# Deeper expert-row ring, with the scan's decay buffers, the shared scratch and the DMA descriptor scratch resized to make room

A Trainium2 kernel in raw Bass, reviewed for correctness before it was run.

## The reference

~~~python
import math
import jax
import jax.numpy as jnp
from jax import lax
import numpy as np
D_MODEL = 1024
BATCH = 1
SEQ = 256
DEPTH = 2
POOL_WINDOWS = (2, 4, 8, 16)
POOL_GROUP_DIM = D_MODEL // 8
POOL_WIDTH = POOL_GROUP_DIM * len(POOL_WINDOWS)
ATTN_HEADS = 8
ATTN_HEAD_DIM = 64
ATTN_WIDTH = ATTN_HEADS * ATTN_HEAD_DIM
DILATED_BRANCHES = ((128, 1), (512, 4), (2048, 16))
ATTN_BLOCK = 128
EVEN_IN_WIDTH = POOL_WIDTH + 3 * ATTN_WIDTH
MIX_WIDTH = POOL_WIDTH + ATTN_WIDTH
SSM_EXPAND = 2
SSM_INNER = SSM_EXPAND * D_MODEL
SSM_HEAD_DIM = 64
SSM_HEADS = SSM_INNER // SSM_HEAD_DIM
SSM_GROUPS = 8
SSM_STATE = 128
SSM_CONV = 4
SSM_CHUNK = 128
SSM_CONV_DIM = SSM_INNER + 2 * SSM_GROUPS * SSM_STATE
SSM_IN_WIDTH = SSM_INNER + SSM_CONV_DIM + SSM_HEADS
PEER_HEADS = 8
PEER_N_KEYS = 128
PEER_N_EXPERTS = PEER_N_KEYS * PEER_N_KEYS
PEER_KEY_DIM = 256
PEER_HALF = PEER_KEY_DIM // 2
PEER_TOPK = 16
PEER_TOKEN_BLOCK = 128
PEER_V_SCALE = PEER_HEADS ** -0.5
N_EVEN = (DEPTH + 1) // 2
N_ODD = DEPTH // 2
EPS = 1e-6
kernel_name = 'hybrid_pool_dilattn_ssd_peer'
def rmsnorm(x, g):
    xf = x.astype(jnp.float32)
    y = xf * lax.rsqrt(jnp.mean(xf * xf, axis=-1, keepdims=True) + EPS)
    return (y * g.astype(jnp.float32)).astype(x.dtype)
def alibi_slopes(n):
    return 2.0 ** (-8.0 * jnp.arange(1, n + 1, dtype=jnp.float32) / n)
def causal_pool_mixer(a, pool_w, pool_scale):
    S = a.shape[1]
    af = a.astype(jnp.float32)
    csum = jnp.cumsum(af, axis=1)
    count = jnp.arange(1, S + 1, dtype=jnp.float32)[None, :, None]
    outs = []
    for i, w in enumerate(POOL_WINDOWS):
        sl = slice(i * POOL_GROUP_DIM, (i + 1) * POOL_GROUP_DIM)
        c = csum[..., sl]
        c_lag = jnp.pad(c, ((0, 0), (w, 0), (0, 0)))[:, :S]
        mean = (c - c_lag) / jnp.minimum(count, float(w))
        mixed = (mean - af[..., sl]).astype(a.dtype)
        outs.append(jnp.einsum('bsc,cd->bsd', mixed, pool_w[i]))
    return jnp.concatenate(outs, axis=-1) * pool_scale
def dilated_branch(q, k, v, window, dilation, slopes):
    Bsz, S, H, E = q.shape
    n_sub = window // dilation
    L = S // dilation
    nb = -(-L // ATTN_BLOCK)
    Lp = nb * ATTN_BLOCK
    def to_sub(t):
        t = t.reshape(Bsz, L, dilation, H, E).transpose(0, 2, 1, 3, 4)
        t = jnp.pad(t, ((0, 0), (0, 0), (0, Lp - L), (0, 0), (0, 0)))
        return t.reshape(Bsz, dilation, nb, ATTN_BLOCK, H, E)
    def with_prev(t):
        prev = jnp.pad(t, ((0, 0), (0, 0), (1, 0), (0, 0), (0, 0), (0, 0)))[:, :, :nb]
        return jnp.concatenate([prev, t], axis=3)
    qb = to_sub(q)
    kk = with_prev(to_sub(k))
    vv = with_prev(to_sub(v))
    s = jnp.einsum('brnqhe,brnkhe->brnhqk', qb, kk, preferred_element_type=jnp.float32)
    qi = jnp.arange(ATTN_BLOCK)[:, None]
    kj = jnp.arange(2 * ATTN_BLOCK)[None, :]
    dist = qi + ATTN_BLOCK - kj
    in_band = (dist >= 0) & (dist <= n_sub)
    has_prev = (jnp.arange(nb) > 0)[:, None, None] | (kj >= ATTN_BLOCK)[None]
    valid = in_band[None] & has_prev
    bias = -slopes[:, None, None] * (dist * dilation).astype(jnp.float32)[None]
    s = s * (ATTN_HEAD_DIM ** -0.5) + bias
    s = jnp.where(valid[:, None], s, -jnp.inf)
    m = jnp.max(s, axis=-1, keepdims=True)
    p = jnp.exp(s - m)
    l = jnp.sum(p, axis=-1, keepdims=True)
    o = jnp.einsum('brnhqk,brnkhe->brnhqe', p, vv.astype(jnp.float32)) / l
    lse = (m + jnp.log(l))[..., 0]
    o = o.transpose(0, 1, 2, 4, 3, 5).reshape(Bsz, dilation, Lp, H, E)[:, :, :L]
    o = o.transpose(0, 2, 1, 3, 4).reshape(Bsz, S, H, E)
    lse = lse.transpose(0, 1, 2, 4, 3).reshape(Bsz, dilation, Lp, H)[:, :, :L]
    lse = lse.transpose(0, 2, 1, 3).reshape(Bsz, S, H)
    return o, lse
def dilated_attention(qkv, q_gain, k_gain):
    Bsz, S, _ = qkv.shape
    q, k, v = jnp.split(qkv, 3, axis=-1)
    q = rmsnorm(q.reshape(Bsz, S, ATTN_HEADS, ATTN_HEAD_DIM), q_gain)
    k = rmsnorm(k.reshape(Bsz, S, ATTN_HEADS, ATTN_HEAD_DIM), k_gain)
    v = v.reshape(Bsz, S, ATTN_HEADS, ATTN_HEAD_DIM)
    slopes = alibi_slopes(ATTN_HEADS)
    outs, lses = [], []
    for window, dilation in DILATED_BRANCHES:
        o, lse = dilated_branch(q, k, v, window, dilation, slopes)
        outs.append(o)
        lses.append(lse)
    wts = jax.nn.softmax(jnp.stack(lses, axis=0), axis=0)
    o = wts[0][..., None] * outs[0] + wts[1][..., None] * outs[1] + wts[2][..., None] * outs[2]
    return o.reshape(Bsz, S, ATTN_WIDTH).astype(qkv.dtype)
def pool_attention_mixer(h, w_in, pool_w, pool_scale, q_gain, k_gain, w_out):
    proj = jnp.einsum('bsd,de->bse', h, w_in)
    a = causal_pool_mixer(proj[..., :POOL_WIDTH], pool_w, pool_scale).astype(h.dtype)
    o = dilated_attention(proj[..., POOL_WIDTH:], q_gain, k_gain)
    return jnp.einsum('bse,ed->bsd', jnp.concatenate([a, o], axis=-1), w_out)
def ssd_chunked_scan(x, dt, A, bm, cm):
    Bsz, S, H, P = x.shape
    G, N = bm.shape[2], bm.shape[3]
    R = H // G
    Q = SSM_CHUNK
    nc = S // Q
    xdt = (x.astype(jnp.float32) * dt[..., None]).reshape(Bsz, nc, Q, G, R, P)
    da = (dt * A).reshape(Bsz, nc, Q, G, R)
    bmc = bm.astype(jnp.float32).reshape(Bsz, nc, Q, G, N)
    cmc = cm.astype(jnp.float32).reshape(Bsz, nc, Q, G, N)
    xs = (jnp.moveaxis(xdt, 1, 0), jnp.moveaxis(da, 1, 0), jnp.moveaxis(bmc, 1, 0), jnp.moveaxis(cmc, 1, 0))
    causal = jnp.tril(jnp.ones((Q, Q), dtype=bool))[None, :, :, None, None]
    def step(state, inp):
        xdt_c, da_c, b_c, c_c = inp
        acum = jnp.cumsum(da_c, axis=1)
        seg = acum[:, :, None] - acum[:, None, :]
        decay = jnp.exp(jnp.where(causal, seg, -jnp.inf))
        cb = jnp.einsum('blgn,bsgn->blsg', c_c, b_c)
        y_diag = jnp.einsum('blsgr,bsgrp->blgrp', cb[..., None] * decay, xdt_c)
        y_off = jnp.einsum('blgn,bgrpn->blgrp', c_c, state) * jnp.exp(acum)[..., None]
        last = acum[:, -1]
        w_state = jnp.exp(last[:, None] - acum)
        new_state = state * jnp.exp(last)[..., None, None] + jnp.einsum(
            'bsgn,bsgrp->bgrpn', b_c, xdt_c * w_state[..., None])
        return new_state, y_diag + y_off
    init = jnp.zeros((Bsz, G, R, P, N), jnp.float32)
    _, ys = lax.scan(step, init, xs)
    return jnp.moveaxis(ys, 0, 1).reshape(Bsz, S, H, P)
def ssd_mixer(h, w_in, conv_w, conv_b, dt_bias, a_log, d_skip, gate_gain, w_out):
    Bsz, S, _ = h.shape
    proj = jnp.einsum('bsd,de->bse', h, w_in)
    z = proj[..., :SSM_INNER]
    xbc = proj[..., SSM_INNER:SSM_INNER + SSM_CONV_DIM]
    dt_raw = proj[..., SSM_INNER + SSM_CONV_DIM:]
    xbc = lax.conv_general_dilated(
        xbc, conv_w[:, None, :], window_strides=(1,), padding=[(SSM_CONV - 1, 0)],
        dimension_numbers=('NWC', 'WIO', 'NWC'), feature_group_count=SSM_CONV_DIM) + conv_b
    xbc = jax.nn.silu(xbc)
    xh = xbc[..., :SSM_INNER].reshape(Bsz, S, SSM_HEADS, SSM_HEAD_DIM)
    bm = xbc[..., SSM_INNER:SSM_INNER + SSM_GROUPS * SSM_STATE].reshape(Bsz, S, SSM_GROUPS, SSM_STATE)
    cm = xbc[..., SSM_INNER + SSM_GROUPS * SSM_STATE:].reshape(Bsz, S, SSM_GROUPS, SSM_STATE)
    dt = jax.nn.softplus(dt_raw.astype(jnp.float32) + dt_bias.astype(jnp.float32))
    A = -jnp.exp(a_log.astype(jnp.float32))
    y = ssd_chunked_scan(xh, dt, A, bm, cm)
    y = y + d_skip.astype(jnp.float32)[:, None] * xh.astype(jnp.float32)
    y = y.reshape(Bsz, S, SSM_INNER) * jax.nn.silu(z.astype(jnp.float32))
    y = rmsnorm(y.reshape(Bsz, S, SSM_GROUPS, SSM_INNER // SSM_GROUPS),
                gate_gain.reshape(SSM_GROUPS, SSM_INNER // SSM_GROUPS))
    y = y.reshape(Bsz, S, SSM_INNER).astype(h.dtype)
    return jnp.einsum('bse,ed->bsd', y, w_out)
def peer_ffn(h, w_q, sub_keys, expert_u, expert_v):
    Bsz, S, D = h.shape
    n = PEER_TOKEN_BLOCK
    hb = h.reshape((Bsz * S) // n, n, D)
    keys = sub_keys.astype(jnp.float32)
    def block(xb):
        q = jnp.einsum('nd,de->ne', xb, w_q).astype(jnp.float32).reshape(n, PEER_HEADS, 2, PEER_HALF)
        s = jnp.einsum('nhie,ike->nhik', q, keys)
        top_s, top_i = lax.top_k(s, PEER_TOPK)
        cand_s = (top_s[:, :, 0, :, None] + top_s[:, :, 1, None, :]).reshape(n, PEER_HEADS, PEER_TOPK * PEER_TOPK)
        cand_i = (top_i[:, :, 0, :, None] * PEER_N_KEYS + top_i[:, :, 1, None, :]).reshape(n, PEER_HEADS, PEER_TOPK * PEER_TOPK)
        best_s, best_pos = lax.top_k(cand_s, PEER_TOPK)
        idx = jnp.take_along_axis(cand_i, best_pos, axis=-1)
        gate = jax.nn.softmax(best_s, axis=-1)
        u = expert_u[idx]
        act = jax.nn.gelu(jnp.einsum('nhkd,nd->nhk', u, xb, preferred_element_type=jnp.float32), approximate=False)
        coef = (gate * act).astype(xb.dtype)
        return jnp.einsum('nhk,nhkd->nd', coef, expert_v[idx])
    return lax.map(block, hb).reshape(Bsz, S, D)
def setup_inputs(seed: int = 0) -> dict:
    key = jax.random.key(seed)
    ks = jax.random.split(key, 24)
    f32 = jnp.float32
    def nrm(k, shape, scale):
        return jax.random.normal(k, shape, f32) * scale
    x = nrm(ks[0], (BATCH, SEQ, D_MODEL), 1.0)
    attn_norm = 1.0 + nrm(ks[1], (DEPTH, D_MODEL), 0.1)
    ffn_norm = 1.0 + nrm(ks[2], (DEPTH, D_MODEL), 0.1)
    even_w_in = nrm(ks[3], (N_EVEN, D_MODEL, EVEN_IN_WIDTH), D_MODEL ** -0.5)
    pool_w = nrm(ks[4], (N_EVEN, len(POOL_WINDOWS), POOL_GROUP_DIM, POOL_GROUP_DIM), POOL_GROUP_DIM ** -0.5)
    pool_scale = 1.0 + nrm(ks[5], (N_EVEN, POOL_WIDTH), 0.1)
    q_gain = 1.0 + nrm(ks[6], (N_EVEN, ATTN_HEAD_DIM), 0.1)
    k_gain = 1.0 + nrm(ks[7], (N_EVEN, ATTN_HEAD_DIM), 0.1)
    even_w_out = nrm(ks[8], (N_EVEN, MIX_WIDTH, D_MODEL), MIX_WIDTH ** -0.5)
    ssm_w_in = nrm(ks[9], (N_ODD, D_MODEL, SSM_IN_WIDTH), D_MODEL ** -0.5)
    conv_w = nrm(ks[10], (N_ODD, SSM_CONV, SSM_CONV_DIM), SSM_CONV ** -0.5)
    conv_b = nrm(ks[11], (N_ODD, SSM_CONV_DIM), 0.02)
    dt0 = jnp.exp(jax.random.uniform(ks[12], (N_ODD, SSM_HEADS), f32, math.log(1e-3), math.log(1e-1)))
    dt_bias = dt0 + jnp.log(-jnp.expm1(-dt0))
    a_log = jnp.log(jax.random.uniform(ks[13], (N_ODD, SSM_HEADS), f32, 1.0, 16.0))
    d_skip = 1.0 + nrm(ks[14], (N_ODD, SSM_HEADS), 0.1)
    gate_gain = 1.0 + nrm(ks[15], (N_ODD, SSM_INNER), 0.1)
    ssm_w_out = nrm(ks[16], (N_ODD, SSM_INNER, D_MODEL), SSM_INNER ** -0.5)
    peer_w_q = nrm(ks[17], (DEPTH, D_MODEL, PEER_HEADS * PEER_KEY_DIM), D_MODEL ** -0.5)
    peer_sub_keys = nrm(ks[18], (DEPTH, 2, PEER_N_KEYS, PEER_HALF), PEER_HALF ** -0.5)
    peer_u = nrm(ks[19], (DEPTH, PEER_N_EXPERTS, D_MODEL), D_MODEL ** -0.5)
    peer_v = nrm(ks[20], (DEPTH, PEER_N_EXPERTS, D_MODEL), PEER_V_SCALE)
    return {'x': x, 'attn_norm': attn_norm, 'ffn_norm': ffn_norm, 'even_w_in': even_w_in,
            'pool_w': pool_w, 'pool_scale': pool_scale, 'q_gain': q_gain, 'k_gain': k_gain,
            'even_w_out': even_w_out, 'ssm_w_in': ssm_w_in, 'conv_w': conv_w, 'conv_b': conv_b,
            'dt_bias': dt_bias, 'a_log': a_log, 'd_skip': d_skip, 'gate_gain': gate_gain,
            'ssm_w_out': ssm_w_out, 'peer_w_q': peer_w_q, 'peer_sub_keys': peer_sub_keys,
            'peer_u': peer_u, 'peer_v': peer_v}
def reference(x, attn_norm, ffn_norm, even_w_in, pool_w, pool_scale, q_gain, k_gain, even_w_out,
              ssm_w_in, conv_w, conv_b, dt_bias, a_log, d_skip, gate_gain, ssm_w_out,
              peer_w_q, peer_sub_keys, peer_u, peer_v):
    h = x
    for layer in range(DEPTH):
        hn = rmsnorm(h, attn_norm[layer])
        i = layer // 2
        if layer % 2 == 0:
            mix = pool_attention_mixer(hn, even_w_in[i], pool_w[i], pool_scale[i], q_gain[i], k_gain[i], even_w_out[i])
        else:
            mix = ssd_mixer(hn, ssm_w_in[i], conv_w[i], conv_b[i], dt_bias[i], a_log[i], d_skip[i], gate_gain[i], ssm_w_out[i])
        h = h + mix.astype(h.dtype)
        ffn = peer_ffn(rmsnorm(h, ffn_norm[layer]), peer_w_q[layer], peer_sub_keys[layer], peer_u[layer], peer_v[layer])
        h = h + ffn.astype(h.dtype)
    return h
_drawn_inputs = setup_inputs
def setup_inputs(seed=0):
    import zlib
    import numpy as np
    out = dict(_drawn_inputs(seed))
    spreads = {}
    factors = {}
    for name, (base, spread) in spreads.items():
        noise = np.random.default_rng([zlib.crc32(name.encode()), seed]).standard_normal(out[name].shape)
        drawn = base * np.exp(spread * noise) if base else spread * noise
        out[name] = jnp.asarray(drawn.astype(out[name].dtype))
    for name, factor in factors.items():
        out[name] = (out[name] * factor).astype(out[name].dtype)
    return out
~~~

## The kernel before

This version passed the check below.

Parts that the change does not touch are left out, as marked.

~~~python
import math
from contextlib import ExitStack
import numpy as np
import concourse.bass as bass
from concourse import mybir
P = 128
D = 1024
KD = D // P
SEQ = 256
NBLK = SEQ // P
DEPTH = 2
POOL_WINDOWS = (2, 4, 8, 16)
NWIN = len(POOL_WINDOWS)
POOL_W = D // 8 * NWIN
HEADS, HD = 8, 64
AW = HEADS * HD
BRANCHES = ((128, 1), (512, 4), (2048, 16))
EPS = 1e-6
SH, SP_, SG, SN, TAPS = 32, 64, 8, 128, 4
SI = SH * SP_
DBUF = 3
BANKS = 2
HPG = SH // SG
GW = HPG * SP_
XBC = SI + 2 * SG * SN
XT = XBC // P
PH, NK, HALF, TOPK = 8, 128, 128, 16
M16 = 2 * PH
WHOLE = TOPK // 2
CAND = WHOLE * TOPK + TOPK - WHOLE
SLOTS = PH * TOPK
CW = 512
CH = KD * CW
NEG = -1.0e30
RING = 10
GROUP = 2
DIAGS = 2 * GROUP
BODY = TOPK
GROUPS = BODY // GROUP
STEPS = SLOTS // BODY
NWB = 2
L0_CHUNKS = 4 + 2 + 4
L1_CHUNKS = 8 + 4 + 4 + 4
CHUNKS = (L0_CHUNKS, L1_CHUNKS)
STAGED = RING // 2
def home_of(t):
    if t < NWB:
        return "wbuf", t
    if t < NWB + STAGED:
        return "ring", t - NWB
    return "wbuf", t - STAGED
T_IN0 = 3
T_ATT = T_IN0 + 14
T_OUT0 = T_ATT + 16
T_END0 = T_OUT0 + 8 + 1
T_IN1 = 5
T_CB = T_IN1 + 32 + 4
T_SCAN = T_CB + 6
T_YT = T_SCAN + 30
T_OUT1 = T_YT + 4
T_END1 = T_OUT1 + 16 + 1
T_END = (T_END0, T_END1)
T_Q, T_PART = 3, 4
T_QUERIES = T_Q + T_PART * PH
PHASES = DEPTH * NBLK
START = [0]
for _phase in range(PHASES):
    START.append(START[-1] + T_END[_phase // NBLK] + T_QUERIES)
EARLY_HEADS = 4
T_EARLY = T_END0 + T_Q + T_PART * EARLY_HEADS - 1
QUERIED_BY = 14
ASKED_BY = 121
HALF_P = P // 2
AHEAD = RING // GROUP
SIDE_SLOTS = (
    ((0, 0.5), (3, 1), (5, 2), (6, T_IN0), (32, T_IN0 + 16), (56, T_OUT0), (70, T_OUT0 + 8), (72, T_END0),
     (74, T_END0 + 1), (76, T_END0 + 2), (77, T_END0 + T_Q)),
    ((0, 0.5), (3, 1), (5, 2), (6, T_IN1 - 2), (9, T_IN1 - 1), (10, T_IN1), (40, T_IN1 + 32), (46, T_CB), (51, T_SCAN),
     (73, T_YT), (76, T_YT + 1), (77, T_YT + 2), (80, T_YT + 3), (81, T_OUT1), (93, T_OUT1 + 16), (94, T_END1),
     (96, T_END1 + 1), (98, T_END1 + 2), (99, T_END1 + T_Q)),
)
FIRST_SIDE = GROUP + 2
KNOTS = [(0, T_EARLY + 1), (QUERIED_BY - 1, START[1])]
for _phase in range(1, PHASES):
    _from = (_phase - 1) * SLOTS + (QUERIED_BY if _phase == 1 else FIRST_SIDE)
    for _slot, _tick in SIDE_SLOTS[_phase // NBLK]:
        KNOTS.append((_from + _slot, START[_phase] + _tick))
    KNOTS.append(((_phase - 1) * SLOTS + ASKED_BY, START[_phase + 1]))
    KNOTS.append((_phase * SLOTS, START[_phase + 1]))
ROUTE_PARTS = 4
ROUTE_LEAD, ROUTE_STEP = 20, 3
ROUTE_DUE = []
for _phase in range(PHASES):
    for _head in range(PH):
        for _part in range(ROUTE_PARTS):
            _due = _phase * SLOTS + _head * TOPK - ROUTE_LEAD + _part * ROUTE_STEP
            ROUTE_DUE.append(max(_due, _part) if _head else _due)
C_ID, C_TRI, C_STRI, C_IOTA = 0, P, 2 * P, 3 * P
C_FOLD = C_IOTA + TOPK
C_GAIN = C_FOLD + HALF_P
C_END = C_GAIN + DEPTH * KD
def shape_constants():
    c = np.zeros((P, C_END), np.float32)
    row, col = np.arange(P)[:, None], np.arange(P)[None, :]
    c[:, C_ID:C_ID + P] = row == col
    c[:, C_TRI:C_TRI + P] = row <= col
    c[:, C_STRI:C_STRI + P] = row > col
    c[:, C_IOTA:C_FOLD] = np.arange(TOPK)
    c[:, C_FOLD:C_GAIN] = row % HALF_P == np.arange(HALF_P)
    bands = np.zeros((P, 3, NWIN, P), np.float32)
    for n, w in enumerate(POOL_WINDOWS):
        lag = col - row
        first = ((lag >= 0) & (lag < w)) / np.minimum(col + 1, w) - (lag == 0)
        later = ((lag >= 0) & (lag < w)) / w - (lag == 0)
        before = ((lag + P >= 0) & (lag + P < w)) / w
        for k, band in enumerate((first, later, before)):
            bands[:, k, n] = band
    return c, bands.reshape(P, -1)
def attention_bias():
    dist = np.arange(P)[:, None] + P - np.arange(2 * P)[None, :]
    count = np.zeros((P, 2 * P))
    for window, dilation in BRANCHES:
        count += (dist >= 0) & (dist <= window) & (dist % dilation == 0)
    logs = np.where(count > 0, np.log(np.maximum(count, 1)), NEG)
    slopes = 2.0 ** (-8.0 * np.arange(1, HEADS + 1) / HEADS)
    bias = -slopes[None, :, None] * dist[:, None, :] + logs[:, None, :]
    return np.ascontiguousarray(bias.reshape(P, HEADS * 2 * P).astype(np.float32))
def build_trunk(nc, io):
    f32, u32 = mybir.dt.float32, mybir.dt.uint32
    ALU = mybir.AluOpType
    ACT = mybir.ActivationFunctionType
    AX = mybir.AxisListType.X
    ctx = ExitStack()
    with ctx:
        def sb(name, cols, dt=f32):
            return ctx.enter_context(nc.sbuf_tensor(name, [P, cols], dt))[:, :]
        def bank(name):
            return ctx.enter_context(nc.psum_tensor(name, [P, CW], f32))[:, :]
        sems = {}
        def sem(name):
            if name not in sems:
                sems[name] = ctx.enter_context(nc.semaphore(name))
            return sems[name]
        h = sb("h", NBLK * D).rearrange("p (b d) -> p b d", b=NBLK)
        hn = sb("hn", NBLK * D).rearrange("p (b d) -> p b d", b=NBLK)
        hnT = sb("hnT", KD * P).rearrange("p (k t) -> p k t", k=KD)
        gains = sb("gains", D)
        wbuf = sb("wbuf", NWB * CH).rearrange("p (n k c) -> p n k c", n=NWB, k=KD)
        ring = sb("ring", RING * 2 * D).rearrange("p (r d) -> p r d", r=RING)
        staged = ring.rearrange("p (n r) d -> p n (r d)", r=2)
        cst = sb("cst", C_END)
        keysT = sb("keysT", DEPTH * 2 * NK).rearrange("p (l i k) -> p l i k", l=DEPTH, i=2)
        rowc = sb("rowc", 2 * HD + 3 * SH)
        colc = sb("colc", NWIN + XT * TAPS + XT + 16)
        dtw = sb("dtw", KD * SH).rearrange("p (k c) -> p k c", k=KD)
        diag = sb("diag", DIAGS * HALF_P).rearrange("p (n c) -> p n c", c=HALF_P)
        dots = sb("dots", BODY)
        acts = sb("acts", BODY)
        coefs = sb("coefs", BODY)
        idx = sb("idx", NBLK * SLOTS, u32)
        gate = sb("gate", NBLK * SLOTS)
        stat = sb("stat", 128)
        norm_root = stat[:, 127:128]
        eA = sb("eA", SH)
        ident = cst[:, C_ID:C_ID + P]
        tri = cst[:, C_TRI:C_TRI + P]
        stri = cst[:, C_STRI:C_STRI + P]
        iota16 = cst[:, C_IOTA:C_IOTA + 16]
        folded = cst[:, C_FOLD:C_FOLD + HALF_P]
        mixer_gain = cst[:, C_GAIN:C_GAIN + DEPTH * KD].rearrange("p (l k) -> p l k", l=DEPTH)
        qk_gain = rowc[:, 0:2 * HD].rearrange("p (i e) -> p i e", i=2)
        dt_bias, a_log, d_skip = (rowc[:, 2 * HD + n * SH:2 * HD + (n + 1) * SH] for n in range(3))
        pool_scale = colc[:, 0:NWIN]
        taps = colc[:, NWIN:NWIN + XT * TAPS].rearrange("p (t j) -> p t j", j=TAPS)
        conv_b = colc[:, NWIN + XT * TAPS:NWIN + XT * TAPS + XT]
        gate_gain = colc[:, NWIN + XT * TAPS + XT:]
        SCRATCH = 12128
        scratch = sb("scratch", SCRATCH)
        class Carve:
            def __init__(self, start=0, end=SCRATCH):
                self.at, self.end = start, end
            def __call__(self, size, pattern=None, **dims):
                part = scratch[:, self.at:self.at + size]
                self.at += size
                assert self.at <= self.end, self.at
                return part.rearrange(pattern, **dims) if pattern else part
        cut = Carve()
        qk = cut(2 * AW, "p (i c) -> p i c", i=2)
        qT_att = cut(4 * P, "p (n t) -> p n t", n=4)
        probs = cut(2 * CW, "p (n c) -> p n c", n=2)
        qk_sq = probs[:, 0]
        probsT = (cut(CW), qk[:, 0])
        mixedT = cut(NWIN * P, "p (n c) -> p n c", c=P)
        mixT = cut(8 * P, "p (k t) -> p k t", k=8)
        bias_t = cut(HEADS * 2 * P, "p (h k) -> p h k", h=HEADS)
        bands = cut(3 * NWIN * P, "p (k n c) -> p k n c", k=3, n=NWIN)
        pool_w = cut(NWIN * P, "p (n c) -> p n c", c=P)
        pool_in = cut(NBLK * AW, "p (b c) -> p b c", b=NBLK)
        v_rows = cut(NBLK * AW, "p (b c) -> p b c", b=NBLK)
        kT = cut(4 * SEQ, "p (n t) -> p n t", n=4)
        cut = Carve()
        conv_in = cut(2 * 4 * (P + TAPS - 1), "p (n j t) -> p n j t", n=2, j=4)
        cut.at = 0
        xdtw = cut(SI)
        cut.at = 0
        decay = cut(DBUF * CW, "p (n r l) -> p n r l", n=DBUF, r=HPG)
        xT = cut(2 * CW, "p (n c) -> p n c", n=2)
        bcT = cut(2 * SG * P, "p (g t) -> p g t", g=2 * SG)
        x_rows = cut(SI)
        y = x_rows
        b_rows = cut(SG * SN)
        xdt = cut(SI)
        dtv = cut(8 * SH, "p (n c) -> p n c", n=8)
        y_tmp = b_rows[:, 0:GW]
        y_square = b_rows[:, GW:GW + CW]
        yT = bcT
        cb = bcT[:, 0:SG]
        state = cut(SG * GW, "p (g c) -> p g c", g=SG)
        carry = cut(XT * (TAPS - 1), "p (t c) -> p t c", t=XT)
        cut = Carve()
        odd_sums = cut(D)
        cut = Carve()
        qT = cut(M16 * P, "p (m t) -> p m t", m=M16)
        squares = cut(D)
        scores = sb("scores", M16 * NK).rearrange("p (m k) -> p m k", m=M16)
        cand = sb("cand", CAND)
        onehot = sb("onehot", 2 * TOPK * TOPK)
        top_s = sb("top_s", 2 * TOPK)
        top_i = sb("top_i", 2 * TOPK, u32)
        top_if = sb("top_if", 2 * TOPK)
        best = sb("best", TOPK)
        best_pos = sb("best_pos", TOPK, u32)
        pos_hi = sb("pos_hi", TOPK, u32)
        pos_lo = sb("pos_lo", TOPK, u32)
        pos_f = sb("pos_f", 3 * TOPK)
        picked = sb("picked", 2 * TOPK)
        expd = sb("expd", TOPK)
        acc = [[bank(f"acc{rows}{half}") for half in range(2)] for rows in range(2)]
        act_banks = [bank(f"act_bank{n}") for n in range(BANKS)]
        dve_banks = [bank(f"dve_bank{n}") for n in range(BANKS)]
        def gain_rows(layer):
            return io["gains"][layer:layer + 1].to_broadcast([P, D])
        block = ctx.enter_context(nc.Block())
        class Lane:
            def __init__(self, eng, own):
                self.eng, self.own, self.count, self.seen = eng, own, {}, {}
            def start(self, instruction, name=None):
                name = name or self.own
                self.count[name] = self.count.get(name, 0) + 1
                instruction.then_inc(sem(name), 1)
                return name, self.count[name]
            def after(self, started):
                self.eng.wait_ge(sem(started[0]), started[1])
            def __call__(self, instruction, name=None):
                self.after(self.start(instruction, name))
            def tell(self, name):
                self.eng.sem_inc(sem(name), 1)
            def need(self, name):
                self.seen[name] = self.seen.get(name, 0) + 1
                self.eng.wait_ge(sem(name), self.seen[name])
        class Emptier:
            def __init__(self, eng, kind, banks):
                self.eng, self.kind, self.banks, self.n = eng, kind, banks, 0
            def take(self):
                self.eng.wait_ge(sem(self.kind + "_full"), self.n + 1)
                self.n += 1
                return self.banks[(self.n - 1) % BANKS]
        class Side:
            def __init__(self, steps):
                self.steps, self.tick = steps, 0
            def upto(self, tick):
                while self.tick <= tick:
                    self.tick = next(self.steps, math.inf)
                return self
        def head_groups(b):
            per = 4 // (b + 1)
            return [list(range(odd + 2 * at, HEADS, 2))[:per] for at in range(0, HEADS // 2, per) for odd in (0, 1)]
        def pace(phase, n):
            return float(np.interp(phase * SLOTS + n, *zip(*KNOTS)))
        def routes_due(phase, n):
            return sum(due <= phase * SLOTS + n for due in ROUTE_DUE) - 1
        def one_after_another(side):
            for phase in range(PHASES):
                yield START[phase] + 0.5
                for tick in side(*divmod(phase, NBLK)):
                    yield START[phase] + tick
        def all_routes(route):
            for phase in range(PHASES):
                for hd in range(PH):
                    for part in route(*divmod(phase, NBLK), hd):
                        yield (phase * PH + hd) * ROUTE_PARTS + part
        @block.sync
        def _(sp):
            sp.dma_start(h[:, 0], io["x"][0:P]).then_inc(sem("x_loaded0"), 16)
            sp.dma_start(cst, io["consts"]).then_inc(sem("consts_loaded"), 16)
            t = first = 0
            for layer in range(DEPTH):
                for b in range(NBLK):
                    for c in range(CHUNKS[layer]):
                        kind, n = home_of(t)
                        w = io["weights"][first + c]
                        if kind == "ring":
                            sp.dma_start(staged[:, n], w).then_inc(sem(f"staged_in{n}"), 16)
                        else:
                            if n >= NWB:
                                sp.wait_ge(sem("chunks_free"), n - NWB + 1)
                            sp.dma_start(wbuf[:, n % NWB].rearrange("p k c -> p (k c)"), w
                                         ).then_inc(sem(f"chunk_in{n % NWB}"), 16)
                        t += 1
                first += CHUNKS[layer]
            for b in range(NBLK):
                sp.wait_ge(sem("out_ready"), b + 1)
                sp.dma_start(io["out"][b * P:(b + 1) * P, :], h[:, b]).then_inc(sem("stored"), 16)
            sp.wait_ge(sem("stored"), 16 * NBLK)
        @block.gpsimd
        def _(pool):
            pool.dma_start(rowc, io["rows"].to_broadcast([P, 2 * HD + 3 * SH])).then_inc(sem("rows_loaded"), 16)
            pool.wait_ge(sem("chunk_in1"), 16)
            pool.dma_start(gains, gain_rows(0)).then_inc(sem("gain_loaded0"), 16)
            pool.dma_start(bands, io["bands"].rearrange("p (k n c) -> p k n c", k=3, n=NWIN)).then_inc(sem("bands_loaded"), 16)
            pool.dma_start(pool_w, io["pool_w"].rearrange("n c d -> c n d")).then_inc(sem("pool_w_loaded"), 16)
            pool.dma_start(colc, io["cols"]).then_inc(sem("cols_loaded"), 16)
            pool.dma_start(bias_t, io["bias"].rearrange("p (h k) -> p h k", h=HEADS)).then_inc(sem("bias_loaded"), 16)
            pool.dma_start(keysT, io["keysT"].rearrange("l i e k -> e l i k")).then_inc(sem("keys_loaded"), 16)
            pool.dma_start(h[:, 1], io["x"][P:2 * P]).then_inc(sem("x_loaded1"), 16)
            pool.dma_start(dtw, io["dt_w"].rearrange("(k p) c -> p k c", p=P)).then_inc(sem("dtw_loaded"), 16)
            def gather(layer, n):
                if n % GROUP == 0:
                    for rows in range(2):
                        pool.wait_ge(sem(f"pairs_summed{rows}"), n // GROUP + 1)
                if n % TOPK == 0:
                    pool.wait_ge(sem("idx_ready"), n // TOPK + 1)
                if n < RING and n % 2 == 0:
                    pool.wait_ge(sem("staged_free"), n // 2 + 1)
                at = n % (NBLK * SLOTS)
                pool.sem_inc(sem("slot_opened"), 1)
                pool.indirect_dma_start(
                    ring[:, n % RING], None, io[f"experts{layer}"],
                    bass.IndirectOffsetOnAxis(idx[:, at:at + 1], 0),
                ).then_inc(sem(f"rows_in{n % RING}"), 16)
            for n in range(PHASES * SLOTS):
                gather(n // (NBLK * SLOTS), n)
        @block.tensor
        def _(pe):
            lane = Lane(pe, "pe_own")
            jobs = {"act": 0, "dve": 0}
            chunks = [0]
            def fill(kind):
                n = jobs[kind]
                if n >= BANKS:
                    pe.wait_ge(sem(kind + "_emptied"), n - BANKS + 1)
                jobs[kind] = n + 1
                return (act_banks if kind == "act" else dve_banks)[n % BANKS]
            def emptied(kind, number=None):
                pe.wait_ge(sem(kind + "_emptied"), number or jobs[kind])
            def next_chunk():
                kind, n = home_of(chunks[0])
# ... lines 358 to 395 left out
            def mixer0(b):
# ... lines 397 to 430 left out
                for n in range(NWIN):
# ... lines 432 to 434 left out
                    if b:
                        ins = pe.matmul(out[:, cols], pool_in[:, b - 1, cols], bands[:, 2, n],
                                        start=False, stop=True)
                ins.then_inc(sem("act_full"), 1)
                yield T_IN0 + 17
# ... lines 440 to 461 left out
                if b == 0:
                    done = [probs_transposes(0)]
                    emptied("dve", pooled)
                    w_out, out = [next_chunk()], [fill("dve")]
                    yield from row_products(out[0], mixT, w_out[0], last=False, tiles=range(NWIN))
                    done.append(probs_transposes(1))
                    for i in range(2):
                        mixed(i, done[i])
                    w_out.append(next_chunk())
                    out.append(fill("dve"))
                    yield from row_products(out[1], mixT, w_out[1], last=False, tiles=range(NWIN))
                    emptied("act")
                    for n in range(2):
                        ins = yield from row_products(out[n], mixT, w_out[n], first=False, tiles=range(NWIN, KD))
                        ins.then_inc(sem("dve_full"), 1)
                    pe.wait_ge(sem("dve_full"), jobs["dve"])
# ... lines 478 to 496 left out
            def mixer1(b):
# ... lines 498 to 552 left out
                def group_out(g):
                    lane.need("weights_ready")
                    out = fill("dve")
                    for r in range(HPG):
                        head = g * HPG + r
                        ins = pe.matmul(out[:, r * SP_:(r + 1) * SP_], decay[:, g % DBUF, r],
                                        xdt[:, head * SP_:(head + 1) * SP_], start=True, stop=True)
                    if b:
# ... lines 561 to 628 left out
            def side(layer, b):
                yield from (mixer1 if layer else mixer0)(b)
                yield from queries(layer, b, T_END[layer])
            def sum_pair(g, q, start=False, stop=False):
                pe.wait_ge(sem("diag_ready"), g * GROUPS + (q + 1))
                last = [None, None]
                for half in range(2):
                    for odd in range(GROUP):
                        n = q * GROUP + odd
                        slot = (g * BODY + n) % RING
                        for rows in range(2):
                            part = slice(rows * HALF_P, (rows + 1) * HALF_P)
# ... lines 641 to 665 left out
        def _(act):
# ... lines 667 to 712 left out
            def mixer1(b):
# ... lines 714 to 744 left out
                for g in range(SG):
                    yield T_SCAN + 3 * g + 2
                    lane.need("decay_args")
                    f(decay[:, g % DBUF], decay[:, g % DBUF], ACT.Exp)
                    lane.tell("decay_exp")
                    if g % 2:
# ... lines 751 to 827 left out
        def _(dve):
# ... lines 829 to 937 left out
            def mixer1(b):
# ... lines 939 to 1002 left out
                def decay_args(g):
                    out = banks_in.take()
                    for r in range(HPG):
                        head = g * HPG + r
                        done = lane.start(dve.tensor_scalar(
                            decay[:, g % DBUF, r], out[:, r * P:(r + 1) * P], dtv[:, 3, head:head + 1], 0.0,
                            ALU.subtract, ALU.min), "dve_emptied" if r == HPG - 1 else None)
                    lane.after(done)
# ... lines 1011 to 1026 left out
                for g in range(SG + 1):
# ... lines 1028 to 1034 left out
                    if g < SG:
                        lane.need("decay_exp")
                        tt(decay[:, g % DBUF], decay[:, g % DBUF], cb[:, g:g + 1].to_broadcast([P, HPG, P]))
                        lane.tell("weights_ready")
                    if g and g % 2 == 0:
# ... lines 1040 to 1050 left out
                for c in range(4):
                    yield T_YT + 1 + c // 2 * 2
                    tt(yT[:, 4 * c:4 * c + 4], banks_in.take().rearrange("p (k t) -> p k t", k=4),
                       gate_gain[:, 4 * c:4 * c + 4].unsqueeze(2).to_broadcast([P, 4, P]), name="dve_emptied")
                for n in range(2):
                    yield T_OUT1 + 8 * n + 8
                    add_to_stream(b, n, banks_in.take(), "dve_emptied")
            def top16(*rows):
                steps = [
                    lambda src, values, places: dve.max(values[:, 0:8], src),
                    lambda src, values, places: dve.max_index(places[:, 0:8], values[:, 0:8], src),
                    lambda src, values, places: dve.match_replace(src, values[:, 0:8], src, NEG),
                    lambda src, values, places: dve.max(values[:, 8:16], src),
                    lambda src, values, places: dve.max_index(places[:, 8:16], values[:, 8:16], src),
                ]
                started = [None] * len(rows)
                for step in steps:
                    for n, row in enumerate(rows):
                        if started[n]:
                            lane.after(started[n])
                        started[n] = lane.start(step(*row))
                lane.after(started[-1])
            def prepare(layer, b, base):
                yield base
                for half in range(layer ^ 1, 2):
                    with_gain(layer, b, half)
                mean_square(b, squares)
                lane(dve.tensor_copy(norm_root, stat[:, 32:33]))
                yield base + T_Q + 1
                lane.need("hn_transposed")
                ts(hn[:, b], hn[:, b], norm_root, None, ALU.mult)
                lane.tell("root_ready")
            def route(layer, b, hd):
                def candidates(hd):
                    first, second = top_s[:, 0:TOPK], top_s[:, TOPK:]
                    grid = cand[:, 0:WHOLE * TOPK].rearrange("p (a b) -> p a b", a=WHOLE)
                    lane.start(dve.tensor_tensor(grid, first[:, 0:WHOLE].unsqueeze(2).to_broadcast([P, WHOLE, TOPK]),
                                                 second.unsqueeze(1).to_broadcast([P, WHOLE, TOPK]), ALU.add))
                    ts(cand[:, WHOLE * TOPK:], first[:, WHOLE:], second[:, 0:1], None, ALU.add)
                    top16((cand, best, best_pos))
                def expert_numbers(hd):
                    row, place, beyond = (pos_f[:, n * TOPK:(n + 1) * TOPK] for n in range(3))
                    key = top_if.rearrange("p (i a) -> p i a", i=2)
                    started = [lane.start(dve.tensor_scalar(pos_hi, best_pos, 4, None, ALU.logical_shift_right)),
                               lane.start(dve.tensor_scalar(pos_lo, best_pos, 15, None, ALU.bitwise_and)),
                               lane.start(dve.tensor_copy(top_if, top_i))]
                    lane.after(started[0])
                    lane.start(dve.tensor_copy(row, pos_hi))
                    lane.after(started[1])
                    lane(dve.tensor_copy(place, pos_lo))
                    stt(beyond, row, float(WHOLE), place, ALU.is_ge, ALU.mult)
                    lane.start(dve.tensor_tensor(row, row, beyond, ALU.add))
                    tt(place, place, beyond, ALU.subtract)
                    hot = onehot.rearrange("p (i s a) -> p i s a", i=2, s=TOPK)
                    flat = onehot.rearrange("p (n a) -> p n a", a=TOPK)
                    tt(flat, pos_f[:, 0:2 * TOPK].unsqueeze(2).to_broadcast([P, 2 * TOPK, TOPK]),
                       iota16.unsqueeze(1).to_broadcast([P, 2 * TOPK, TOPK]), ALU.is_equal)
                    tt(hot, hot, key.unsqueeze(2).to_broadcast([P, 2, TOPK, TOPK]))
                    lane(dve.reduce_sum(picked, flat, AX))
                    stt(row, picked[:, 0:TOPK], float(NK), picked[:, TOPK:], ALU.mult, ALU.add)
                    at = b * SLOTS + hd * TOPK
                    lane(dve.tensor_copy(idx[:, at:at + TOPK], row))
                    lane.tell("idx_ready")
                yield 0
                lane.need("scores_ready")
                top16(*((scores[:, 2 * hd + i], top_s[:, i * TOPK:(i + 1) * TOPK],
                         top_i[:, i * TOPK:(i + 1) * TOPK]) for i in range(2)))
                lane.tell("scores_taken")
                yield 1
                candidates(hd)
                ts(expd, best, best[:, 0:1], None, ALU.subtract)
                lane.tell("best_ready")
                yield 2
                expert_numbers(hd)
                yield 3
                lane.need("best_exp")
                total = stat[:, 72:73]
                lane(dve.reduce_sum(total, expd, AX))
                lane(dve.reciprocal(total, total))
                ts(gate[:, b * SLOTS + hd * TOPK:b * SLOTS + (hd + 1) * TOPK], expd, total, None, ALU.mult)
            def side(layer, b):
                yield from (mixer1 if layer else mixer0)(b)
                yield from prepare(layer, b, T_END[layer])
            def dot(phase, g, n):
                at = g * BODY + n
                slot = at % RING
                dve.wait_ge(sem(f"rows_in{slot}"), 16 * (at // RING + 1))
                dve.tensor_tensor_reduce(out=ring[:, slot, 0:D], in0=ring[:, slot, 0:D], in1=hn[:, phase % NBLK],
                                         scale=1.0, scalar=0.0, op0=ALU.mult, op1=ALU.add,
                                         accum_out=dots[:, n:n + 1]).then_inc(sem("dot_done"), 1)
            def coefficients(phase, g, q):
                dve.wait_ge(sem("gelu_done"), g * GROUPS + (q + 1))
                cols = slice(q * GROUP, (q + 1) * GROUP)
                at = g * BODY + (q * GROUP - phase // NBLK * NBLK * SLOTS)
                dve.tensor_tensor(coefs[:, cols], acts[:, cols], gate[:, bass.ds(at, GROUP)],
                                  ALU.mult).then_inc(sem("coef_done"), 1)
            def all_summed(phase):
                for rows in range(2):
                    dve.wait_ge(sem(f"pairs_summed{rows}"), (phase + 1) * STEPS * GROUPS + AHEAD)
            def add_even(phase):
                all_summed(phase)
                for half in range(2):
                    for rows in range(2):
                        part = slice(rows * HALF_P, (rows + 1) * HALF_P)
                        out = h[part, phase % NBLK, half * CW:(half + 1) * CW]
                        started = lane.start(dve.tensor_tensor(out, out, acc[rows][half][part], ALU.add))
                lane.after(started)
                lane.tell("acc_read")
            def add_odd(phase):
                lane.need("odd_copied")
                tt(h[:, phase % NBLK], h[:, phase % NBLK], odd_sums, ALU.add)
            def add_last(phase):
                add_even(phase)
                for half in range(2):
                    for rows in range(2):
                        part = slice(rows * HALF_P, (rows + 1) * HALF_P)
                        home = slice((1 - rows) * HALF_P, (2 - rows) * HALF_P)
                        out = h[part, phase % NBLK, half * CW:(half + 1) * CW]
                        started = lane.start(dve.tensor_tensor(out, out, acc[rows][half][home], ALU.add))
                lane.after(started)
            def experts(phase, beside, routes):
                first = phase * STEPS
                for n in range(SLOTS):
                    g = first + n // BODY
                    dot(phase, g, n % BODY)
                    if n == GROUP and phase:
                        add_even(phase - 1)
                    if n == GROUP + 1 and phase:
                        add_odd(phase - 1)
                        if phase == PHASES - 1:
                            lane.tell("out_ready")
                    if n >= FIRST_SIDE or not phase:
                        beside.upto(pace(phase, n))
                    routes.upto(routes_due(phase, n))
                    if n % GROUP == GROUP - 1:
                        coefficients(phase, g, n % BODY // GROUP)
            dve.wait_ge(sem("x_loaded0"), 16)
            beside, routes = Side(one_after_another(side)), Side(all_routes(route))
            beside.upto(T_EARLY)
            routes.upto(ROUTE_PARTS - 1)
            for phase in range(PHASES):
                experts(phase, beside, routes)
            add_last(PHASES - 1)
            lane.tell("out_ready")
def chunked(w):
    k, n = w.shape
    w = w.reshape(k // D, KD, P, n // CW, CW)
    return w.transpose(3, 0, 2, 1, 4).reshape(-1, P, CH)
def tiles_last(v):
    return v.reshape(-1, P).T
def kernel(**inputs):
    import concourse.bacc as bacc
    from concourse.bass_utils import run_bass_kernel_spmd
    a = {k: np.asarray(v) for k, v in inputs.items()}
    w_in = a["ssm_w_in"][0]
    even = a["even_w_in"][0]
    pooled, q_and_k, v = np.split(even, [POOL_W, POOL_W + 2 * AW], axis=1)
    consts, bands = shape_constants()
    for layer in range(DEPTH):
        consts[:, C_GAIN + layer * KD:C_GAIN + (layer + 1) * KD] = tiles_last(a["attn_norm"][layer])
    weights = [chunked(np.concatenate([q_and_k, pooled, v], axis=1)), chunked(a["even_w_out"][0]), chunked(a["peer_w_q"][0]),
               chunked(w_in[:, SI:SI + XBC]), chunked(w_in[:, 0:SI]), chunked(a["ssm_w_out"][0]),
               chunked(a["peer_w_q"][1])]
    conv_w = a["conv_w"][0].reshape(TAPS, XT, P).transpose(2, 1, 0).reshape(P, XT * TAPS)
    arrays = {
        "x": a["x"].reshape(SEQ, D),
        "gains": a["ffn_norm"],
        "weights": np.concatenate(weights, axis=0),
        "dt_w": w_in[:, SI + XBC:],
        "rows": np.concatenate([a["q_gain"][0], a["k_gain"][0], a["dt_bias"][0], a["a_log"][0],
                                a["d_skip"][0]])[None, :],
        "cols": np.concatenate([tiles_last(a["pool_scale"][0]), conv_w, tiles_last(a["conv_b"][0]),
                                tiles_last(a["gate_gain"][0])], axis=1),
        "pool_w": a["pool_w"][0],
        "keysT": a["peer_sub_keys"].transpose(0, 1, 3, 2),
        "experts0": np.concatenate([a["peer_u"][0], a["peer_v"][0]], axis=1),
        "experts1": np.concatenate([a["peer_u"][1], a["peer_v"][1]], axis=1),
        "consts": consts, "bands": bands, "bias": attention_bias(),
    }
    arrays = {"in_" + k: np.ascontiguousarray(v) for k, v in arrays.items()}
    nc = bacc.Bacc("TRN2", target_bir_lowering=False, num_devices=1)
    io = {k[3:]: nc.dram_tensor(k, v.shape, mybir.dt.from_np(v.dtype), kind="ExternalInput").ap()
          for k, v in arrays.items()}
    io["out"] = nc.dram_tensor("out", (SEQ, D), mybir.dt.float32, kind="ExternalOutput").ap()
    build_trunk(nc, io)
    r = run_bass_kernel_spmd(nc, [arrays], core_ids=[0])
    return r.results[0]["out"].reshape(1, SEQ, D)
~~~

## The change

The expert phases stream gathered rows through `ring`, and a deeper ring lets the gathers run further ahead of the dots and pair sums. The change raises `RING` from 10 to 12, which also stages one more weight chunk in the ring at the start. The space comes from a smaller DMA descriptor scratch, two decay buffers in the SSD scan instead of three, and a `SCRATCH` cut to the largest remaining carve.

~~~diff
--- before.py
+++ after.py
@@ -17,9 +17,9 @@
 BRANCHES = ((128, 1), (512, 4), (2048, 16))
 EPS = 1e-6
 SH, SP_, SG, SN, TAPS = 32, 64, 8, 128, 4
 SI = SH * SP_
-DBUF = 3
+DBUF = 2
 BANKS = 2
 HPG = SH // SG
 GW = HPG * SP_
 XBC = SI + 2 * SG * SN
@@ -31,9 +31,9 @@
 SLOTS = PH * TOPK
 CW = 512
 CH = KD * CW
 NEG = -1.0e30
-RING = 10
+RING = 12
 GROUP = 2
 DIAGS = 2 * GROUP
 BODY = TOPK
 GROUPS = BODY // GROUP
@@ -173,9 +173,9 @@
         pool_scale = colc[:, 0:NWIN]
         taps = colc[:, NWIN:NWIN + XT * TAPS].rearrange("p (t j) -> p t j", j=TAPS)
         conv_b = colc[:, NWIN + XT * TAPS:NWIN + XT * TAPS + XT]
         gate_gain = colc[:, NWIN + XT * TAPS + XT:]
-        SCRATCH = 12128
+        SCRATCH = 11776
         scratch = sb("scratch", SCRATCH)
         class Carve:
             def __init__(self, start=0, end=SCRATCH):
                 self.at, self.end = start, end
@@ -1227,9 +1227,9 @@
         "experts1": np.concatenate([a["peer_u"][1], a["peer_v"][1]], axis=1),
         "consts": consts, "bands": bands, "bias": attention_bias(),
     }
     arrays = {"in_" + k: np.ascontiguousarray(v) for k, v in arrays.items()}
-    nc = bacc.Bacc("TRN2", target_bir_lowering=False, num_devices=1)
+    nc = bacc.Bacc("TRN2", target_bir_lowering=False, num_devices=1, dynamic_dma_scratch_size=4096)
     io = {k[3:]: nc.dram_tensor(k, v.shape, mybir.dt.from_np(v.dtype), kind="ExternalInput").ap()
           for k, v in arrays.items()}
     io["out"] = nc.dram_tensor("out", (SEQ, D), mybir.dt.float32, kind="ExternalOutput").ap()
     build_trunk(nc, io)
~~~

## The check

The check is the build for the chip, then a run in the instruction-level simulator with its race detector on. The run must end, and the outputs must be finite and agree with the reference within bounds. The ways it can end:

A. it passes
B. a data race: two accesses to the same memory (SBUF, PSUM or DRAM) that nothing orders, a PSUM bank conflict among them
C. a semaphore race: a wait that different increments can meet, or an increment or clear that is not ordered with a wait and can change what the wait sees
D. deadlock or hang: instructions wait on each other for ever, whether the build finds the cycle, the simulator stops, or the run times out
E. NaN or inf turns up in an output or on the way
F. wrong values: finite, but they differ from the reference by more than the check allows
G. a read of memory that was never written or still holds another tile's data, or an access out of bounds
H. the build refuses the kernel: no space, an operand or instruction that the hardware rules do not allow, or a check of the builder such as low-precision accumulation
I. the chip stops the program with an error

## The review, before the run

**Space.** The `sb` tensors summed to 52524 columns (210096 bytes per partition) before. The ring adds 16384 bytes and the scratch gives back 1408, so the new total is 225072 bytes. The Trainium skill's SBUF page gives 224 KiB active on trn2. Less 4096 bytes, if the new argument counts bytes per partition, that leaves 225280. It fits with 208 bytes over, which is tight for padding or builder constants.

**Carve limits.** The layer 0 carve ends at `kT`, exactly 11776. The layer 1 carve now ends at 11616. The assert in `Carve` holds for both.

**Ring credits.** `AHEAD` becomes 6. Gather 12 reuses slot 0 and waits for `pairs_summed` ≥ 7, which is six credits plus the first pair, if the hidden credits follow `AHEAD`. `dots`, `acts` and `coefs` wrap at 16. Gather n+16 needs pair (n+4)/2 summed, so column n has been consumed. Safe.

**Staging.** `STAGED` is 6, so chunks 2 to 7 go to the ring and chunks 8 and 9 to `wbuf`. Gather 10 waits for `staged_free` ≥ 6, meaning chunk 7, which serves query heads 2 and 3. `T_EARLY` covers four heads before the expert loop, and the side work runs on to slot 13, so no cycle appears.

**Descriptors.** The largest shown Pool load is `dtw`, about 1024 short runs over 16 engines. A gather has 128 rows. A smaller descriptor area should cost waiting at most, unless the builder enforces a minimum.

**Decay buffers.** `decay_args(g)` now overwrites what PE read in `group_out(g-2)`. This is safe only if DVE takes that group's bank first; those lines are hidden. An order that runs arguments ahead of taking the older output needed the third buffer.

**Aliases in the layer 1 carve.** This place deserves the least trust. `conv_in = cut(2 * 4 * (P + TAPS - 1), ...)` takes 2·4·131 = 1048 columns, [0, 1048). Then `cut.at = 0` rewinds and `decay = cut(DBUF * CW, ...)` is laid over it.

With three buffers `decay` spanned [0, 1536), so `xT` began at 1536, clear of `conv_in`. With two buffers `decay` spans [0, 1024), and `xT` begins at 1024. Columns [1024, 1048) now belong to both `xT` and `conv_in`.

The shared part is the last 24 columns of `conv_in[:, 1, 3]` (tile 3 of odd chunks, tokens 104 to 127). It is also the first 24 columns of `xT[:, 0]` (first tile of even chunks, tokens 0 to 23).

`decay` over `conv_in` is harmless because the scan follows the convolution. `xT`, by its name and place, holds convolution output awaiting transposition into `x_rows`, so it is live during the convolution. Both buffers are doubled, so chunk 1 should fill `conv_in[:, 1]` while chunk 0's result sits in `xT[:, 0]`.

Ordinary handshakes cover an `xT` buffer against its own reuse two chunks later, and a `conv_in` buffer likewise. Nothing would order `conv_in[:, 1]` against `xT[:, 0]`, which were disjoint when those waits were written. One engine's write for chunk 1 can meet another's write or read for chunk 0. If some wait did serialise them in the wrong order, the result would be corrupted x values.

**Other moved aliases.** `xdtw` [0, 2048) now covers `decay` and all of `xT`, both dead by then. `qT`, `squares` and `odd_sums` meet regions already sequenced between phases. `carry` moves from outside the layer 0 carve to [11520, 11616), inside `kT`. That is safe if it is cleared inside `mixer1`, and a wrong-value risk if cleared at the start. `state` overlapped `kT` before too.

**Numerics and dtypes** are untouched.

Chances: A 6%, B 77%, C 1%, D 3%, E 1%, F 6%, G 1%, H 4%, I 1%.

Forecast: B.

## The result

The version failed with a data race.

~~~text
RaceCondition: Single-core race (core 0)
WRITE(scratch) without proper synchronization with prior op READ(scratch) which is PE instruction #1191, but this WRITE is only synchronized with PE instructions through #1190.
Prior Instruction I-4274 :  PE Matmult wait:S[act_emptied]>=59 out=[dt.float32@act_bank0_set:[[512, 128], [1, 128]]] in=[dt.float32@cst_set:[[480, 128], [1, 128]], dt.float32@scratch_set+1024:[[11776, 128], [1, 128]]] start_tensor_calc=True stop_tensor_calc=True is_transpose=True tile_size=(128, 128) tile_position=(0, 0) 
Current Instruction I-8202 : ACT Activation wait:S[act_full]>=60 out=[dt.float32@scratch_set+527:[[11776, 128], [131, 4], [1, 128]]] in=[dt.float32@act_bank1_set:[[512, 128], [1, 512]], 0, 1, 0] func=ActivationFunctionType.Copy  update:S[act_emptied]++1
~~~

## The repair

A later version passed the same check. Against the failing version:

~~~diff
--- before.py
+++ after.py
@@ -198,18 +198,19 @@
         pool_in = cut(NBLK * AW, "p (b c) -> p b c", b=NBLK)
         v_rows = cut(NBLK * AW, "p (b c) -> p b c", b=NBLK)
         kT = cut(4 * SEQ, "p (n t) -> p n t", n=4)
         cut = Carve()
         conv_in = cut(2 * 4 * (P + TAPS - 1), "p (n j t) -> p n j t", n=2, j=4)
         cut.at = 0
         xdtw = cut(SI)
         cut.at = 0
         decay = cut(DBUF * CW, "p (n r l) -> p n r l", n=DBUF, r=HPG)
+        cut.at = 2 * 4 * (P + TAPS - 1)
         xT = cut(2 * CW, "p (n c) -> p n c", n=2)
         bcT = cut(2 * SG * P, "p (g t) -> p g t", g=2 * SG)
         x_rows = cut(SI)
         y = x_rows
         b_rows = cut(SG * SN)
         xdt = cut(SI)
         dtv = cut(8 * SH, "p (n c) -> p n c", n=8)
         y_tmp = b_rows[:, 0:GW]
         y_square = b_rows[:, GW:GW + CW]
~~~

## Why

**The layout.** In the layer 1 carve, `conv_in` takes 2·4·131 = 1048 columns, [0, 1048). Then `cut.at = 0` rewinds, `decay = cut(DBUF * CW, ...)` is laid over it, and `xT = cut(2 * CW, ...)` begins where `decay` ends. `xT` was clear of `conv_in` only because `decay` happened to be the longer of the two.

With `DBUF = 3`, `decay` ended at 1536, past 1048. With `DBUF = 2` it ends at 1024, so `xT` starts 24 columns inside `conv_in`. The Carve assert checks only the upper end (`assert self.at <= self.end`) and cannot see this.

**The message.** The ACT write is at scratch+527 with [131, 4] and [1, 128]. `conv_in[:, 1]` begins at 524, and 524 + (TAPS − 1) = 527. Its fourth row runs from 527 + 3·131 = 920 through 1047. The PE read is at scratch+1024 with [1, 128], columns 1024 to 1151, which is the first tile of `xT[:, 0]`. The shared columns are 1024 to 1047.

**The order of events.** PE's `fill` waits for `n - BANKS + 1`, so `act_emptied>=59` means job n = 60 (counted from 0), bank 60 % 2 = 0. This matches `act_bank0`. ACT's `take` waits for `self.n + 1`, so `act_full>=60` is job 59, bank 1. This matches `act_bank1`.

- ACT empties job 58, which brings `act_emptied` to 59.
- That count lets PE begin job 60, which transposes out of `xT[:, 0]` as PE instruction #1191.
- Job 59 is complete on PE by #1190, so `act_full` reaches 60 and ACT may copy job 59 into `conv_in[:, 1]`.

From there both engines are free to run. ACT has waited for PE only through #1190. PE waited for emptying 59, and this ACT write is what produces the sixtieth. Neither waits for the other. That handshake protects the PSUM banks; while the two SBUF buffers were disjoint it did not have to protect them from each other.

**The repair.** The added line `cut.at = 2 * 4 * (P + TAPS - 1)` starts `xT` at 1048, the end of `conv_in`. `decay` ends at 1024, below that. The carve then ends at 11616 + 24 = 11640, within 11776. The two buffers no longer share a byte, so there is nothing left to order. This cures the fault and does not merely silence the check.

`RING = 12`, `DBUF = 2`, `SCRATCH = 11776` and `dynamic_dma_scratch_size=4096` all stay in the version that passed. Two decay buffers are therefore enough for the scan itself. The ring, the smaller scratch and the smaller DMA scratch are not the fault.

**Not settled.** The tool reported this one race and no output values, so whether the values would have been wrong is not shown. Other pairs in the same 24 columns may also have been unordered, such as a write of `xT[:, 0]` against a read of `conv_in[:, 1]`. Which chunk jobs 59 and 60 belong to cannot be counted from the printed lines.

## On a chip

Yes, it could do harm. If ACT's copy landed before or during PE's read, the transpose would take up to 24 columns of another chunk's convolution input, giving finite wrong values. This rests on the code and on the Trainium skill's architecture overview, which says the engines run in parallel and that unsynchronised access to the same memory is a real hazard; nothing was run on a chip.

## The review in hindsight

The review was right in letter and place. The deciding step was to recompute the carve with the new `DBUF`: "With two buffers `decay` spans [0, 1024), and `xT` begins at 1024. Columns [1024, 1048) now belong to both `xT` and `conv_in`." It then asked whether any existing wait joins the two, and reasoned that those waits were written for disjoint buffers.

Its detail, tokens 104 to 127 of tile 3 in `conv_in[:, 1]` against the first columns of `xT[:, 0]`, matches the printed addresses exactly. It did not name the two engines; they were ACT writing and PE reading for a transpose.

Its other doubts, among them the two decay buffers, the hidden ring credits, the 208 spare bytes and the moved `carry`, are closed by the later version. That version keeps all four changes and passes, with `carry` still inside the range of `kT`.

## What to carry to other kernels

When a buffer shrinks in a hand-carved region, recompute the start and end of everything laid out after it, and of everything it is laid over. A rewind such as `cut.at = 0` means the next buffer must begin past every overlaid one that is live at the same time as it, not merely past the last one cut; here `xT` may lie inside `xdtw`, but not inside `conv_in`. A check that only tests the end of the arena will not find an overlap inside it. Waits that keep PSUM banks apart need not order two SBUF buffers that have newly come to share bytes.
